# A change to a kernel

A Trainium2 kernel in raw Bass. Each change is traced through the code before it is run; then its result is given, and at the end why.

## The inputs

From the reference program:

~~~python
D_MODEL = 2048
BATCH = 1
SEQ = 256
DEPTH = 1
CHUNK = 64
HEAD_DIM = 64
A_Q_HEADS = D_MODEL // 2 // HEAD_DIM
A_KV_HEADS = A_Q_HEADS // 8
A_GROUP = A_Q_HEADS // A_KV_HEADS
A_WINDOW = 128
A_WINDOW_CHUNKS = A_WINDOW // CHUNK
B_HEADS = D_MODEL // 2 // HEAD_DIM
B_LEFT_CHUNKS = 8
B_REL_CLIP = 256
T5_BUCKETS = 32
T5_MAX_DIST = 128
D_FF = -(-8 * D_MODEL // (3 * 256)) * 256
A_QW = A_Q_HEADS * HEAD_DIM
A_KVW = A_KV_HEADS * HEAD_DIM
B_W = B_HEADS * HEAD_DIM
IN_COLS = A_QW + 2 * A_KVW + 3 * B_W + 2 * D_MODEL
EPS = 1e-6
NEG = -1e30
kernel_name = 'hybrid_swa_sink_chunk_relbias_block'
_drawn_inputs = setup_inputs
def setup_inputs(seed: int = 0) -> dict:
    key = jax.random.key(seed)
    ks = jax.random.split(key, 17)
    def nrm(k, shape, scale):
        return jax.random.normal(k, shape, jnp.float32) * scale
    return {
        'x': nrm(ks[0], (BATCH, SEQ, D_MODEL), 1.0),
        'norm_mix_g': 1.0 + nrm(ks[1], (DEPTH, D_MODEL), 0.02),
        'w_in': nrm(ks[2], (DEPTH, D_MODEL, IN_COLS), D_MODEL ** -0.5),
        'q_norm_a': 1.0 + nrm(ks[3], (DEPTH, HEAD_DIM), 0.02),
        'k_norm_a': 1.0 + nrm(ks[4], (DEPTH, HEAD_DIM), 0.02),
        'sink_a': nrm(ks[5], (DEPTH, A_Q_HEADS), 1.0),
        't5_bias': nrm(ks[6], (T5_BUCKETS, A_Q_HEADS), 0.3),
        'q_norm_b': 1.0 + nrm(ks[7], (DEPTH, HEAD_DIM), 0.02),
        'k_norm_b': 1.0 + nrm(ks[8], (DEPTH, HEAD_DIM), 0.02),
        'rel_bias_b': nrm(ks[9], (DEPTH, B_HEADS, 2 * B_REL_CLIP + 1), 0.3),
        'w_branch_a': nrm(ks[10], (DEPTH, A_QW, D_MODEL), A_QW ** -0.5),
        'w_branch_b': nrm(ks[11], (DEPTH, B_W, D_MODEL), B_W ** -0.5),
        'w_out': nrm(ks[12], (DEPTH, D_MODEL, D_MODEL), D_MODEL ** -0.5),
        'norm_ffn_g': 1.0 + nrm(ks[13], (DEPTH, D_MODEL), 0.02),
        'w_ffn_gate': nrm(ks[14], (DEPTH, D_MODEL, D_FF), D_MODEL ** -0.5),
        'w_ffn_up': nrm(ks[15], (DEPTH, D_MODEL, D_FF), D_MODEL ** -0.5),
        'w_ffn_down': nrm(ks[16], (DEPTH, D_FF, D_MODEL), D_FF ** -0.5),
    }
def setup_inputs(seed=0):
    import zlib
    import numpy as np
    out = dict(_drawn_inputs(seed))
    spreads = {}
    factors = {'norm_mix_g': 8.0,
     'q_norm_a': 8.0,
     'k_norm_a': 8.0,
     'sink_a': 8.0,
     'q_norm_b': 8.0,
     'k_norm_b': 8.0,
     'norm_ffn_g': 3.788}
    for name, (base, spread) in spreads.items():
        noise = np.random.default_rng([zlib.crc32(name.encode()), seed]).standard_normal(out[name].shape)
        drawn = base * np.exp(spread * noise) if base else spread * noise
        out[name] = __import__('jax').numpy.asarray(drawn.astype(out[name].dtype))
    for name, factor in factors.items():
        out[name] = (out[name] * factor).astype(out[name].dtype)
    return out
~~~

## The kernel

This version passes the check below. Parts that the changes do not touch are left out, as marked.

~~~python
from contextlib import ExitStack
import numpy as np
import concourse.bass as bass
from concourse import mybir
F32 = mybir.dt.float32
F32R = mybir.dt.float32r
ACT = mybir.ActivationFunctionType
ALU = mybir.AluOpType
AX = mybir.AxisListType
P = 128
COLS = 512
GROUP = COLS // P
HD = 64
PIECE_KT = 2
CHUNK_KT = 4
RAW_SLOTS = 4
SPLIT_SLOTS = 4
BIAS_SLOTS = 4
FF_BLOCKS = 4
UNIT_KT = 4
UNIT = UNIT_KT * COLS
HI_SLOTS = 4
LO_SLOTS = 3
QUAD_SLOTS = 6
EPS = 1e-6
NEG = -1e30
REL = 384
SPINS = (6, 6, 12, 4)
ORIGIN = 255
class Job:
    def __init__(self, kind, n, weight, row0, col0, cols, kts, lhs, kt0, pair):
        self.kind = kind
        self.n = n
        self.first = n == 0
        self.weight, self.row0, self.col0, self.cols = weight, row0, col0, cols
        self.kts, self.pieces = kts, kts // PIECE_KT
        self.lhs, self.kt0 = lhs, kt0
        self.pair = pair
        self.piece0 = 0
        self.off = 0
        self.set = None
        self.slot = 0
        self.done = 0
        self.prev = self.before = None
# ... lines 45 to 56 left out
        j.before = stepped(a.before, b.before, i, False)
# ... lines 58 to 63 left out
    def job(kind, n, weight, row0, col0, cols, kts, lhs, kt0, pair=None):
        if pair is None:
            pair = turn[0]
            turn[0] ^= 1
        jobs.append(Job(kind, n, weight, row0, col0, cols, kts, lhs, kt0, pair))
        return jobs[-1]
# ... lines 70 to 96 left out
        j.before = last_of.get(j.pair)
# ... lines 98 to 100 left out
            sets += 1
    at = 0
    for start, width, count in loops:
        segments.append(jobs[at:start])
        segments.append((jobs[start:start + width], jobs[start + width:start + 2 * width], count))
        at = start + width * count
    segments.append(jobs[at:])
    return jobs, segments
class Unit:
    def __init__(self, panel, name, raw, kt0):
        self.panel, self.name, self.raw, self.kt0 = panel, name, raw, kt0
        self.index = self.hi = self.lo = 0
class Panel:
    def __init__(self, n, kind, col, kts, prev):
        self.n, self.kind, self.col, self.kts, self.prev = n, kind, col, kts, prev
        self.block = self.block_slot = self.row = self.down = 0
        self.unit, self.order = {}, []
        self.slot, self.landed = {}, {}
    def add_unit(self, name, raw, kt0):
        self.unit[name] = Unit(self, name, raw, kt0)
    def add_products(self):
        for name, raw in (("M1", "11"), ("M5", "11"), ("M6", "11"), ("M2", "21"), ("M7", "12"), ("M3", "22"),
                          ("M4", "21")):
            self.add_unit(name, raw, 0)
        rest = self.kts // UNIT_KT - 2
        for half in range(2):
            for i in range(rest):
                name = f"N{2 * half + i}"
                self.add_unit(name, name, (2 + i) * UNIT_KT)
    def index(self, *names):
        return max(self.unit[name].index for name in names if name in self.unit)
    @property
    def a_done(self):
        return self.index("M2", "N0", "N1")
    @property
    def b_done(self):
        return self.index("M4", "N0", "N1")
    @property
    def c_done(self):
        return self.index("M3", "N2", "N3")
class Load:
    def __init__(self, panel, name, half, kt0):
        self.panel, self.name, self.half, self.kt0 = panel, name, half, kt0
        self.slot, self.freed = 0, None
FIRST_ORDER = ("O0", "M1", "O1", "M5", "O2", "M6", "O3", "M2", "M7", "N0", "M3", "N1", "M4")
ORDER = ("M1", "N2-", "M5", "N3-", "M6", "M2", "M7", "N0", "M3", "N1", "M4")
SHORT_ORDER = ("M1", "N2-", "M5", "N3-", "M6", "M2", "M7", "M3", "N0", "M4")
def plan_panels(kt, ff_cols, d_cols, first_index):
    last_out = Panel(-1, "out", d_cols - 1, kt, None)
    for i in range(kt // UNIT_KT):
        last_out.add_unit(f"O{i}", f"O{i}", i * UNIT_KT)
    panels = []
    def panel(kind, col, kts):
        panels.append(Panel(len(panels), kind, col, kts, panels[-1] if panels else None))
        panels[-1].add_products()
        return panels[-1]
    down = 0
    for block, ff in enumerate(range(0, ff_cols, FF_BLOCKS)):
        k = min(FF_BLOCKS, ff_cols - ff)
        for i in range(k):
            p = panel("gu", ff + i, kt)
            p.block, p.block_slot = block, i
        for m in range(d_cols // 2):
            p = panel("down", m, k * GROUP)
            p.block, p.row, p.down = block, ff * GROUP, down
            down += 1
    index = first_index
    for p in panels:
        short = p.kind == "down" and p.col == 0 and p.kts < kt
        for name in SHORT_ORDER if short else ORDER if p.n else FIRST_ORDER:
            owner = p.prev if name[-1] == "-" else last_out if name[0] == "O" else p
            if name[0:2] in owner.unit:
                p.order.append(owner.unit[name[0:2]])
        if p is panels[-1]:
            p.order += [p.unit[name] for name in ("N2", "N3") if name in p.unit]
        for u in p.order:
            u.index = index
            index += 1
    return last_out, panels
def plan_splits(units, first_out, pieces):
    hi = [first_out, pieces - 2, pieces, None]
    lo = [first_out, pieces - 2, pieces]
    for u in units:
        if u.panel.n == 1 and hi[-1] is None:
            hi[-1] = pieces
        u.hi = min((i for i in range(HI_SLOTS) if hi[i] is not None), key=lambda i: hi[i])
        u.lo = min(range(LO_SLOTS), key=lambda i: lo[i])
        u.hi_after, u.lo_after = hi[u.hi], lo[u.lo]
        hi[u.hi] = lo[u.lo] = u.index + 1
def plan_loads(units, first_free):
    loads, held, count = [], [None] * QUAD_SLOTS, [0] * QUAD_SLOTS
    needs = {"M1": ("11",), "M5": ("12",), "M6": ("22",), "M2": ("21",)}
    where = {"11": (0, 0), "12": (1, 0), "21": (0, UNIT_KT), "22": (1, UNIT_KT)}
    for u in units:
# ... lines 195 to 200 left out
    def last_use(load):
        p = load.panel
        return {"11": lambda: p.unit["M4"].index - 0.5, "12": lambda: p.unit["M7"].index,
                "22": lambda: p.index("M3", "M7"), "21": lambda: p.unit["M4"].index}.get(
                    load.name, lambda: p.unit[load.name].index)()
    for load in loads:
# ... lines 207 to 212 left out
        load.panel.slot[load.name] = slot
        load.panel.landed[load.name] = 16 * count[slot]
    return loads
def build(nc, x, norm_mix_g, w_in, q_norm_a, k_norm_a, sink_a, t5_bias, q_norm_b, k_norm_b, rel_bias_b,
          w_branch_a, w_branch_b, w_out, norm_ffn_g, w_ffn_gate, w_ffn_up, w_ffn_down, onehot, out):
    _, S, D = x.shape
    T = S // P
    KT = D // P
    NB = D // COLS
    QA, QB = w_branch_a.shape[1], w_branch_b.shape[1]
    KVA = (w_in.shape[2] - QA - 3 * QB - 2 * D) // 2
    HA = QA // HD
    KVH = KVA // HD
    PAIRS = QA // P
    NATT = 2 * PAIRS
    NH = COLS // HD
    NG = 2 * KT + 4
    HP = P // 2
    assert T == 2 and KVA == P and QA == QB and HA == t5_bias.shape[1] and S == 4 * HD
    jobs, segments = plan(D, QA, KVA, QB)
    PIECES = jobs[-1].piece0 + jobs[-1].pieces
    last_out, panels = plan_panels(KT, w_ffn_gate.shape[2] // COLS, NB, PIECES)
    units = [u for panel in panels for u in panel.order]
    loads = plan_loads(units, [PIECES - 2 * RAW_SLOTS + 2 * slot + 2 for slot in range(RAW_SLOTS)] + [0, 1])
    SETS = 2 + max(j.set for j in jobs if j.set is not None)
    FIRST_OUT = next(j.piece0 for j in jobs if j.kind == "out")
# ... lines 239 to 242 left out
    with ExitStack() as ctx:
        top = [nc.sbuf_base + (-nc.sbuf_base) % 64]
        def take(nbytes):
            offset = top[0]
            top[0] += nbytes + (-nbytes) % 32
            return offset
        def at(name, shape, dt, offset):
            return nc.alloc_sbuf_tensor_at(name, shape, dt, offset=offset)
        def sb(name, shape, dt=F32):
            return at(name, shape, dt, take(int(np.prod(shape[1:])) * 4))
        def sem(name):
            return ctx.enter_context(nc.semaphore(name))
# ... lines 255 to 319 left out
        x_rs = sb("x_rs", [P, T])
        h_ss = sb("h_ss", [P, T, NB])
        h_sum = sb("h_sum", [P, T])
        h_ms = sb("h_ms", [P, T])
        h_rs = sb("h_rs", [P, T])
# ... lines 325 to 335 left out
        table = nc.dram_tensor("bias_table_a", [HA, REL], F32, kind="Internal").ap()
        bank = [ctx.enter_context(nc.psum_tensor(f"bank{i}", [P, COLS], F32)) for i in range(8)]
        S_BANK, T_BANK = 4, 6
# ... lines 339 to 360 left out
        x_rs_ready = sem("x_rs_ready")
        h_ss_ready = sem("h_ss_ready")
        h_sum_ready = sem("h_sum_ready")
        h_rs_ready = sem("h_rs_ready")
        x_turned = sem("x_turned")
# ... lines 366 to 397 left out
        sum_ready = sem("sum_ready")
# ... lines 399 to 427 left out
        def evacuated(j):
            return {"qk": lambda: (heads_ready, j.set + 1), "kv": lambda: (heads_ready, j.set + 1),
                    "v": lambda: (v_ready, j.n + 1), "ga": lambda: (ga_ready, j.n + 1),
                    "gb": lambda: (gb_open, T * (j.n + 1)), "ba": lambda: (branch_a_gated, T * (j.n + 1)),
                    "bb": lambda: (branch_b_gated, T * (j.n + 1)), "out": lambda: (h_ready, j.n + 1)}[j.kind]()
        def staged_for(j):
            return {"qk": lambda: (heads_normed, j.set + 1), "kv": lambda: (heads_normed, j.set + 1),
                    "bb": lambda: (merged, j.n + 1), "out": lambda: (h_ready, j.n + 1)}[j.kind]()
        def set_read(j):
            return {"qk": lambda: (qk_ready, T * (j.set + 1)), "kv": lambda: (qk_ready, T * (j.set + 1)),
                    "bb": lambda: (mT_ready, T * (j.n + 1)), "out": lambda: (scaled_ready, j.n + 1)}[j.kind]()
        def columns(j):
            return bass.ds(j.n * COLS, COLS) if not isinstance(j.n, int) else slice(j.n * COLS, (j.n + 1) * COLS)
        def columns_of(n):
            return slice(n * COLS, (n + 1) * COLS)
        def downs_before(panel):
            return len([p for p in panels if p.kind == "down" and p.n < panel.n])
        def hidden_turned(panel):
            return T * panel.col - panel.block - (panel.block_slot > 0)
        def groups(n):
            return bass.ds(n * GROUP, GROUP) if not isinstance(n, int) else slice(n * GROUP, (n + 1) * GROUP)
        def tokens(t):
            return slice(t * P, (t + 1) * P)
        def by_group(tile):
            return tile.rearrange("p (k s) -> p k s", k=GROUP)
        def scores_of(tile, e, t):
            return tile[:, e, 0:2 * P] if t else tile[:, e, 2 * P:3 * P]
        def att_step(j, k, ahead):
            a = j.piece0 + k - ATT_PIECE0 - ahead
            return a if a >= 0 and isinstance(j.off, int) else -1
        def run(engine, do_job):
            for segment in segments:
                if isinstance(segment, list):
                    for j in segment:
                        do_job(j)
                else:
                    first, second, count = segment
                    with engine.Fori(0, count) as i:
                        for a, b in zip(first, second):
                            do_job(stepped(a, b, i))
        def sums(panel, name):
            return {"P": 3 * panel.n + 1, "R": 3 * panel.n + 2, "Z": 3 * panel.n + 3}[name]
        def a_bank(panel):
            return bank[0]
        def b_bank(panel):
            return bank[1]
        def c_bank(panel):
            return bank[2 + 2 * ((panel.n + 1) % 2)]
        def e_bank(panel):
            return bank[3 + 2 * ((panel.n + 1) % 2)]
        block = ctx.enter_context(nc.Block())
        @block.sync
        def _(sp):
            x_view = x[0].rearrange("(t p) d -> p t d", p=P)
            out_view = out[0].rearrange("(t p) d -> p t d", p=P)
            def load_chunk(j, q):
                c = j.piece0 // 2 + q
                slot = c % RAW_SLOTS
                if c >= RAW_SLOTS:
                    sp.wait_ge(lo_ready, 2 * (c - RAW_SLOTS) + 2 + j.off)
                w = weights[j.weight]
                rows = slice(j.row0 + q * CHUNK_KT * P, j.row0 + (q + 1) * CHUNK_KT * P)
                src = w[0, rows, bass.ds(j.col0, j.cols)].rearrange("(k p) n -> p k n", p=P)
                dst = raw[:, slot, 0:CHUNK_KT * j.cols].rearrange("p (k n) -> p k n", n=j.cols)
                sp.dma_start(dst, src).then_inc(landed[slot], 16)
            def load_first(j, k):
                width = PIECE_KT * P
                cs = slice(k * width, (k + 1) * width)
                sp.dma_start(x_rows[:, :, cs], x_view[:, :, cs]).then_inc(x_landed[k], 16)
                src = weights[j.weight][0, cs, bass.ds(j.col0, j.cols)].rearrange("(k p) n -> p k n", p=P)
                dst = raw[:, k // 2, k % 2 * PIECE_KT * COLS:(k % 2 + 1) * PIECE_KT * COLS]
                sp.dma_start(dst.rearrange("p (k n) -> p k n", n=COLS), src).then_inc(first_landed[k], 16)
# ... lines 500 to 557 left out
            last_gu = [panel for panel in panels if panel.kind == "gu"][-1]
            sp.wait_ge(piece_used, last_gu.index("M3", "M7") + 1)
            sp.wait_ge(out_added0, 16 * (last.down - last.col))
            sp.wait_ge(out_added1, 16 * (last.down - last.col))
# ... lines 562 to 571 left out
        def _(pool):
            steps = [0]
            def in_order(ins):
                steps[0] += 1
                ins.then_inc(pool_step, 1)
                pool.wait_ge(pool_step, steps[0])
# ... lines 578 to 588 left out
            def rsqrt(dst, mean, sums, n, width, ready):
                in_order(nc.gpsimd.tensor_scalar(mean, sums, 1.0 / n, EPS, ALU.mult, ALU.add))
                nc.gpsimd.tensor_tensor(dst, mean, minus_half[:, 0:width], ALU.pow).then_inc(ready, 1)
            pool.wait_ge(x_ss_ready, T)
# ... lines 593 to 602 left out
            def store_h(n):
                cs = columns_of(n)
                pool.wait_ge(h_ready, n + 1)
                pool.dma_start(out_view[:, :, cs], h[:, :, cs]).then_inc(h_stored, 16)
            for n in range(NB - 1):
                store_h(n)
            def sum_q(panel):
                pool.wait_ge(quad_landed[panel.slot["22"]], panel.landed["22"])
                pool.wait_ge(sum_ready, sums(panel, "P"))
                pool.dma_start(quad[panel.slot["12"]][:], quad[panel.slot["22"]][:],
                               accum_op=ALU.add).then_inc(q_summed, 16)
            def add_out(panel, half):
                evacuated, added = ((evacuated0, out_added0), (evacuated1, out_added1))[half]
                cs = slice((2 * panel.col + half) * COLS, (2 * panel.col + half + 1) * COLS)
                pool.wait_ge(evacuated, T * (panel.down + 1))
                pool.dma_start(out_view[:, :, cs], evac[:], accum_op=ALU.add).then_inc(added, 16)
            for panel in panels:
                sum_q(panel)
                if panel.n == 0:
                    store_h(NB - 1)
                    pool.wait_ge(h_sum_ready, 1)
                    rsqrt(h_rs[:], h_ms[:], h_sum[:], D, T, h_rs_ready)
                    pool.wait_ge(h_stored, 16 * NB)
                if panel.prev is not None and panel.prev.kind == "down":
                    add_out(panel.prev, 0)
                    add_out(panel.prev, 1)
        @block.scalar
        def _(act):
            A = nc.scalar.activation
            def split_hi(j, k):
                p = j.piece0 + k
                c = p // 2
                if j.prev is None:
                    act.wait_ge(first_landed[p], 16)
                else:
                    act.wait_ge(landed[c % RAW_SLOTS], 16 * (c // RAW_SLOTS) + 2 * j.off)
                if p >= SPLIT_SLOTS:
                    act.wait_ge(piece_used, p - SPLIT_SLOTS + 1 + j.off)
                w = PIECE_KT * j.cols
                A(w_hi[:, p % SPLIT_SLOTS, 0:w], raw[:, c % RAW_SLOTS, (p % 2) * w:(p % 2 + 1) * w],
                  ACT.Copy).then_inc(hi_ready, 1)
            def out_of_psum(j, dst, cols, func=ACT.Copy, scale=x_rs):
                for t in range(T):
                    ins = A(dst(t), bank[2 * j.pair + t][:, cols], func, scale=scale[:, t:t + 1])
                return ins
            def gained_to_hi(i):
                act.wait_ge(x_turned, i + 1)
                for c in range(2):
                    kt = 2 * i + c
                    ins = A(xT_hi[:, kt, :], bank[4 + i % 4][:, c * S:(c + 1) * S], ACT.Copy, scale=g_col[:, kt:kt + 1])
                ins.then_inc(x_hi_ready, 1)
            def scaled_to_hi(n):
                act.wait_ge(scaled_ready, n + 1)
                ts = 1 if n == 0 else T
                A(xT_hi[:, groups(n), :].rearrange("p k (t s) -> p t k s", t=T)[:, 0:ts],
                  staged[:].rearrange("p t (k s) -> p t k s", k=GROUP)[:, 0:ts], ACT.Copy).then_inc(scaled_hi, 1)
            def turned_to_hi(j, dst, at_group):
                act.wait_ge(turned, j.set + 1)
                for t in range(T):
                    A(dst[:, groups(at_group), tokens(t)], bank[T_BANK + t][:].rearrange("p (k s) -> p k s", k=GROUP),
                      ACT.Copy).then_inc(rows_hi, 1)
# ... lines 664 to 681 left out
            def follow(j, k):
# ... lines 683 to 702 left out
                if j.kind == "gb" and k == 3:
                    act.wait_ge(ga_ready, NB)
                    if not j.first:
                        act.wait_ge(merged, j.n)
# ... lines 707 to 712 left out
                if j.kind == "out" and k == 4:
                    act.wait_ge(h_ready, j.n + 1)
                    if j.n:
                        act.wait_ge(h_ss_ready, T * j.n)
                    for t in range(T):
                        A(side_b[:, t, :], h[:, t, columns(j)], ACT.Square,
                          accum_out=h_ss[:, t, j.n:j.n + 1]).then_inc(h_ss_ready, 1)
                if j.kind == "out" and k == 6:
                    scaled_to_hi(j.n)
# ... lines 722 to 726 left out
            def exp_scores(i):
                s = i % 2
                act.wait_ge(top_ready, i + 1)
                for e in range(2):
                    for t in range(T):
                        v = scores_of(prob[:, s], e, t)
                        q = 2 * e + t
                        A(v, v, ACT.Exp, bias=minus_top[:, s, q:q + 1],
                          accum_out=row_sum[:, s, q:q + 1]).then_inc(exp_ready, 1)
                A(sink_exp[:, s, :], sink_gap[:, s, :], ACT.Exp).then_inc(exp_ready, 1)
            def copy_probT(i):
                act.wait_ge(prob_turned, i + 1)
                A(probT[:, i % 2, 0, :], bank[T_BANK][:, 0:3 * P], ACT.Copy).then_inc(probT_ready0, 1)
            def split_o(i):
                act.wait_ge(o_summed, i + 1)
                A(oT_hi[:, (i % 2) * PAIRS + i // 2, :], bank[T_BANK][:, 0:S], ACT.Copy).then_inc(o_hi, 1)
# ... lines 743 to 765 left out
            def unit_hi(u):
                panel, slot = u.panel, u.panel.slot[u.raw]
                if u.name in ("M5", "M6", "M4"):
                    act.wait_ge(sum_ready, sums(panel, {"M5": "P", "M6": "R", "M4": "Z"}[u.name]))
                elif u.name == "M7":
                    act.wait_ge(q_summed, 16 * (panel.n + 1))
                else:
                    act.wait_ge(quad_landed[slot], panel.landed[u.raw])
                act.wait_ge(piece_used, u.hi_after)
                if u.hi == HI_SLOTS - 1:
                    act.wait_ge(xT_ready, KT // PIECE_KT + NB)
                A(u_hi[u.hi][:], quad[slot][:], ACT.Copy).then_inc(hi_ready, 1)
            def gate_opened(panel, t):
                if t == 0:
                    act.wait_ge(a_summed, panel.n + 1)
                    if panel.col == 0:
                        act.wait_ge(h_rs_ready, 1)
                    else:
                        act.wait_ge(turned, SETS + panel.col)
                    if panel.block and panel.block_slot == 0:
                        act.wait_ge(out_added1, 16 * downs_before(panel))
                else:
                    act.wait_ge(piece_used, panel.b_done + 1)
                A(side_a[:, t, :], (a_bank, b_bank)[t](panel)[:], ACT.Sigmoid, scale=h_rs[:, t:t + 1]).then_inc(gate_open, 1)
# ... lines 790 to 800 left out
                    act.wait_ge(piece_used, panel.b_done + 1)
                else:
                    act.wait_ge(a_summed, panel.n + 1)
                which = ((a_bank, b_bank), (c_bank, e_bank))[half][t]
                A(evac[:, t, :], which(panel)[:], ACT.Copy).then_inc((evacuated0, evacuated1)[half], 1)
            def copy_m5(panel):
                act.wait_ge(piece_used, panel.unit["M5"].index + 1)
                if panel.n:
                    act.wait_ge(e_seeded, panel.n)
                A(m5, by_group(e_bank(panel)[:]), ACT.Copy).then_inc(m5_copied, 1)
            def copy_m1(panel):
                act.wait_ge(piece_used, panel.unit["M1"].index + 1)
                before = panel.prev
                if before is None:
                    act.wait_ge(h_ready, NB - 1)
                elif before.kind == "gu":
                    act.wait_ge(gate_ready, T * (before.col + 1))
                else:
                    act.wait_ge(evacuated0, T * (before.down + 1))
                A(b_bank(panel)[:], a_bank(panel)[:], ACT.Copy).then_inc(m1_copied, 1)
            def hidden_hi(panel):
                act.wait_ge(turned, SETS + panel.col + 1)
                if panel.block_slot == 0:
                    if panel.block:
                        act.wait_ge(fs_ready, panel.block)
                    A(f21, by_group(bank[T_BANK + 1][:]), ACT.Copy).then_inc(f21_ready, 1)
                for t in range(1 if panel.block_slot == 0 else T):
                    A(fT_hi[:, groups(panel.block_slot), tokens(t)], by_group(bank[T_BANK + t][:]),
                      ACT.Copy).then_inc(rows_hi, 1)
            def forms_hi(panel):
                act.wait_ge(fs_summed, panel.block + 1)
                A(fs_hi[:], fs[:], ACT.Copy).then_inc(fs_hi_ready, 1)
            def squares_of(n):
                act.wait_ge(h_ready, n + 1)
                for t in range(T):
                    A(side_b[:, t, :], h[:, t, columns_of(n)], ACT.Square,
                      accum_out=h_ss[:, t, n:n + 1]).then_inc(h_ss_ready, 1)
            def first_unit(u):
                panel = panels[0]
                if u.name == "M6":
                    copy_m1(panel)
                if u.name == "M7":
                    copy_m5(panel)
                unit_hi(u)
                if u.name == "O1":
                    squares_of(NB - 2)
                if u.name == "O2":
                    scaled_to_hi(NB - 2)
                if u.name == "M7":
                    squares_of(NB - 1)
                if u.name == "M3":
                    scaled_to_hi(NB - 1)
            def next_unit(panel, u):
                before = panel.prev
                if u.name == "M6":
                    copy_m1(panel)
                if u.name == "M7":
                    copy_m5(panel)
                unit_hi(u)
                own = u.panel is panel
                if before.kind == "gu":
                    if u.name == "N2" and not own:
                        gate_opened(before, 0)
                    if u.name == "M5":
                        gate_opened(before, 1)
                    if u.name == "N1" or u.name == "M3" and "N1" not in panel.unit:
                        hidden_hi(before)
                    if u.name == "M4" and before.block_slot == 1:
                        forms_hi(before)
                else:
                    if u.name == "N2" and not own:
                        evacuate(before, 0, 0)
                    if u.name == "M5":
                        evacuate(before, 0, 1)
                    if u.name == "M4":
                        evacuate(before, 1, 0)
                        evacuate(before, 1, 1)
            for u in panels[0].order:
                first_unit(u)
            for panel in panels[1:]:
                for u in panel.order:
                    next_unit(panel, u)
        @block.vector
        def _(dve):
            V = nc.vector
            steps = [0]
            def in_order(ins):
                steps[0] += 1
                ins.then_inc(dve_step, 1)
                dve.wait_ge(dve_step, steps[0])
            def split_lo(j, k):
                p = j.piece0 + k
                dve.wait_ge(hi_ready, p + 1 + j.off)
                w = PIECE_KT * j.cols
                V.tensor_tensor(w_lo[:, p % SPLIT_SLOTS, 0:w],
                                raw[:, p // 2 % RAW_SLOTS, (p % 2) * w:(p % 2 + 1) * w],
                                w_hi[:, p % SPLIT_SLOTS, 0:w].bitcast(F32), ALU.subtract).then_inc(lo_ready, 1)
            def gained_to_lo(i):
                dve.wait_ge(x_hi_ready, i + 1)
                for c in range(2):
                    kt = 2 * i + c
                    ins = V.scalar_tensor_tensor(xT_lo[:, kt, :], bank[4 + i % 4][:, c * S:(c + 1) * S],
                                                 g_col[:, kt:kt + 1], xT_hi[:, kt, :].bitcast(F32),
                                                 ALU.mult, ALU.subtract)
                ins.then_inc(xT_ready, 1)
            def scale_h(n, sets):
                dve.wait_ge(turned, sets)
                if n:
                    dve.wait_ge(xT_ready, KT // PIECE_KT + n)
                g0 = KT + n * GROUP
                for t in range(T):
                    ins = V.tensor_tensor(by_group(staged[:, t, :]), by_group(bank[T_BANK + t][:]),
                                          g_col[:, g0:g0 + GROUP, None].to_broadcast([P, GROUP, P]), ALU.mult)
                ins.then_inc(scaled_ready, 1)
            def scaled_to_lo(n):
                dve.wait_ge(scaled_hi, n + 1)
                turn = "p k (t s) -> p t k s"
                ts = 1 if n == 0 else T
                V.tensor_tensor(xT_lo[:, groups(n), :].rearrange(turn, t=T)[:, 0:ts],
                                staged[:].rearrange("p t (k s) -> p t k s", k=GROUP)[:, 0:ts],
                                xT_hi[:, groups(n), :].bitcast(F32).rearrange(turn, t=T)[:, 0:ts],
                                ALU.subtract).then_inc(xT_ready, 1)
            def turned_to_lo(dst_hi, dst_lo, at_group, sets_before, ready):
                for t in range(T):
                    dve.wait_ge(rows_hi, T * sets_before + t + 1)
                    V.tensor_tensor(dst_lo[:, groups(at_group), tokens(t)],
                                    bank[T_BANK + t][:].rearrange("p (k s) -> p k s", k=GROUP),
                                    dst_hi[:, groups(at_group), tokens(t)].bitcast(F32),
                                    ALU.subtract).then_inc(ready, 1)
            def head_view(tile, nh):
                return tile[:, :, 0:nh * HD].rearrange("p t (h d) -> p t h d", d=HD)
            def add_to_h(j, ready):
                for t in range(T):
                    ins = V.tensor_tensor(h[:, t, columns(j)], bank[2 * j.pair + t][:], h[:, t, columns(j)], ALU.add)
                ins.then_inc(ready, 1)
            def follow(j, k):
                if k == 3 and j.kind in ("ba", "bb", "out"):
                    dve.wait_ge(piece_used, j.piece0 + j.pieces + j.off)
                if j.kind in ("qk", "kv"):
                    nh = NH if j.kind == "qk" else KVH
                    heads = head_view(side_a, nh)
                    if k == 3:
                        dve.wait_ge(heads_ready, j.set + 1)
                        in_order(V.tensor_tensor(head_view(side_b, nh), heads, heads, ALU.mult))
                        if j.set:
                            dve.wait_ge(q_rs_ready, j.set)
                        V.tensor_reduce(q_ss[:, 0:T * nh], head_view(side_b, nh), AX.X, ALU.add)\
                            .then_inc(q_ss_ready, 1)
                    if k == 4:
# ... lines 950 to 967 left out
                if j.kind == "bb" and k == 3:
# ... lines 969 to 973 left out
                    dve.wait_ge(turned, j.set)
                    V.tensor_tensor(staged[:], side_a[:], side_b[:], ALU.add).then_inc(merged, 1)
                if j.kind == "bb" and k == 5:
                    turned_to_lo(mT_hi, mT_lo, j.n, j.n, mT_ready)
                if j.kind == "out":
# ... lines 979 to 983 left out
                    if k == 6:
# ... lines 985 to 988 left out
                        if j.n == 1:
                            V.tensor_tensor(by_group(xs[:, 0, :]), x21, by_group(staged[:, 1, :]), ALU.subtract)
                            in_order(V.scalar_tensor_tensor(xs[:, 1, :], xs[:, 2, :], -1.0, staged[:, 1, :],
                                                            ALU.mult, ALU.subtract))
                            V.tensor_tensor(xs[:, 3, :], xs[:, 1, :], staged[:, 0, :], ALU.add).then_inc(xs_summed, 1)
                    if k == 7 and j.n == 1:
                        dve.wait_ge(xs_hi_ready, 1)
                        V.tensor_tensor(xs_lo[:], xs[:], xs_hi[:].bitcast(F32), ALU.subtract).then_inc(xs_ready, 1)
            def softmax_top(i):
# ... lines 998 to 1004 left out
                for e in range(2):
                    for t in range(T):
# ... lines 1007 to 1010 left out
                        ins = V.tensor_tensor_reduce(out=scores_of(prob[:, s], e, t), in0=scores, in1=tile, scale=1.0,
                                                     scalar=start, op0=ALU.add, op1=ALU.max,
                                                     accum_out=top_logit[:, s, q:q + 1])
                ins.then_inc(scores_read, 1)
# ... lines 1015 to 1022 left out
            def softmax_scale(i):
                s = i % 2
                dve.wait_ge(exp_ready, 5 * (i + 1))
                in_order(V.tensor_tensor(denom[:, s, :], row_sum[:, s, :], sink_exp[:, s, :], ALU.add))
                in_order(V.reciprocal(inv[:, s, :], denom[:, s, :]))
                for e in range(2):
                    for t in range(T):
                        v = scores_of(prob[:, s], e, t)
                        V.tensor_scalar(v, v, inv[:, s, 2 * e + t:2 * e + t + 1], None, ALU.mult)\
                            .then_inc(prob_ready, 1)
            def copy_probT(i):
                dve.wait_ge(prob_turned, i + 1)
                V.tensor_copy(probT[:, i % 2, 1, :], bank[T_BANK + 1][:, 0:3 * P]).then_inc(probT_ready1, 1)
            def split_o(i):
                dve.wait_ge(o_hi, i + 1)
                at_kt = (i % 2) * PAIRS + i // 2
                V.tensor_tensor(oT_lo[:, at_kt, :], bank[T_BANK][:, 0:S], oT_hi[:, at_kt, :].bitcast(F32),
                                ALU.subtract).then_inc(o_ready, 1)
# ... lines 1041 to 1077 left out
            def unit_lo(u):
                dve.wait_ge(hi_ready, u.index + 1)
                dve.wait_ge(piece_used, u.lo_after)
                V.tensor_tensor(u_lo[u.lo][:], quad[u.panel.slot[u.raw]][:], u_hi[u.hi][:].bitcast(F32),
                                ALU.subtract).then_inc(lo_ready, 1)
            def sum_p(panel):
                dve.wait_ge(quad_landed[panel.slot["12"]], panel.landed["12"])
                dst = quad[panel.slot["11"]][:]
                V.tensor_tensor(dst, dst, quad[panel.slot["12"]][:], ALU.add).then_inc(sum_ready, 1)
            def sum_r(panel):
                dve.wait_ge(quad_landed[panel.slot["22"]], panel.landed["22"])
                dst = quad[panel.slot["11"]][:]
                V.tensor_tensor(dst, dst, quad[panel.slot["22"]][:], ALU.add).then_inc(sum_ready, 1)
            def sum_z(panel):
                dst = quad[panel.slot["21"]][:]
                V.tensor_tensor(dst, dst, quad[panel.slot["11"]][:], ALU.add).then_inc(sum_ready, 1)
            def seed_c(panel):
                dve.wait_ge(piece_used, panel.unit["M6"].index + 1)
                two_back = panel.prev.prev if panel.prev is not None else None
                if panel.n == 1:
                    dve.wait_ge(h_ready, NB)
                if two_back is not None and two_back.kind == "down":
                    dve.wait_ge(evacuated1, T * (two_back.down + 1))
                dve.wait_ge(m5_copied, panel.n + 1)
                V.tensor_tensor(by_group(c_bank(panel)[:]), m5, by_group(b_bank(panel)[:]),
                                ALU.subtract).then_inc(c_seeded, 1)
            def seed_e(panel):
                dve.wait_ge(piece_used, panel.unit["M7"].index + 1)
                V.tensor_tensor(by_group(e_bank(panel)[:]), m5, by_group(b_bank(panel)[:]),
                                ALU.subtract).then_inc(e_seeded, 1)
            def gated(panel, t):
                dve.wait_ge(gate_open, T * panel.col + t + 1)
                V.scalar_tensor_tensor(side_a[:, t, :], (a_bank, b_bank)[t](panel)[:], h_rs[:, t:t + 1], side_a[:, t, :],
                                       ALU.mult, ALU.mult).then_inc(gate_ready, 1)
            def hidden(panel, t):
                if t:
                    dve.wait_ge(piece_used, panel.c_done + 1)
                else:
                    dve.wait_ge(c_summed, panel.n + 1)
                dve.wait_ge(gate_ready, T * panel.col + t + 1)
                V.scalar_tensor_tensor(side_a[:, t, :], (c_bank, e_bank)[t](panel)[:], h_rs[:, t:t + 1],
                                       side_a[:, t, :], ALU.mult, ALU.mult).then_inc(hidden_ready, 1)
            def hidden_lo(panel):
                top = [bank[T_BANK + t][:] for t in range(T)]
                first = panel.block_slot == 0
                dve.wait_ge(rows_hi, T * NB + hidden_turned(panel) + (1 if first else T))
                if first:
                    if panel.block == 0:
                        dve.wait_ge(h_stored, 16 * NB)
                    dve.wait_ge(f21_ready, panel.block + 1)
                    in_order(V.tensor_tensor(by_group(fs[:, 2, :]), by_group(top[0]), f21, ALU.subtract))
                if panel.block_slot == 1:
                    V.tensor_tensor(by_group(fs[:, 0, :]), f21, by_group(top[1]), ALU.subtract)
                    in_order(V.scalar_tensor_tensor(fs[:, 1, :], fs[:, 2, :], -1.0, top[1], ALU.mult, ALU.subtract))
                    V.tensor_tensor(fs[:, 3, :], fs[:, 1, :], top[0], ALU.add).then_inc(fs_summed, 1)
                for t in range(1 if first else T):
                    V.tensor_tensor(fT_lo[:, groups(panel.block_slot), tokens(t)], by_group(top[t]),
                                    fT_hi[:, groups(panel.block_slot), tokens(t)].bitcast(F32),
                                    ALU.subtract).then_inc(fT_ready, 1)
            def forms_lo(panel):
                dve.wait_ge(fs_hi_ready, panel.block + 1)
                V.tensor_tensor(fs_lo[:], fs[:], fs_hi[:].bitcast(F32), ALU.subtract).then_inc(fs_ready, 1)
            def add_last_to_h():
                dve.wait_ge(piece_used, last_out.unit[f"O{KT // UNIT_KT - 1}"].index + 1)
                for t in range(T):
                    cs = columns_of(NB - 1)
                    ins = V.tensor_tensor(h[:, t, cs], bank[2 + t][:], h[:, t, cs], ALU.add)
                ins.then_inc(h_ready, 1)
            def first_unit(u):
                panel = panels[0]
                unit_lo(u)
                if u.name == "M1":
                    sum_p(panel)
                if u.name == "O1":
                    dve.wait_ge(piece_used, PIECES)
                    add_to_h(jobs[-1], h_ready)
                if u.name == "M5":
                    sum_r(panel)
                    scale_h(NB - 2, SETS - 1)
                if u.name == "O2":
                    scaled_to_lo(NB - 2)
                if u.name == "M7":
                    seed_c(panel)
                    add_last_to_h()
                if u.name == "N0":
                    scale_h(NB - 1, SETS)
                    dve.wait_ge(h_ss_ready, T * NB)
                    V.tensor_reduce(h_sum[:], h_ss[:], AX.X, ALU.add).then_inc(h_sum_ready, 1)
                if u.name == "M3":
                    seed_e(panel)
                    scaled_to_lo(NB - 1)
                if u.name == "N1":
                    sum_z(panel)
            def next_unit(panel, u):
                before = panel.prev
                gu = before.kind == "gu"
                own = u.panel is panel
                unit_lo(u)
                if u.name == "M1":
                    sum_p(panel)
                    if gu:
                        gated(before, 0)
                if u.name == "M5" and gu:
                    gated(before, 1)
                if u.name == "N3" and not own or u.name == "M5" and "N3" not in before.unit:
                    sum_r(panel)
                if u.name == "M2":
                    sum_z(panel)
                    if gu:
                        hidden(before, 0)
                if u.name == "M7":
                    if gu:
                        hidden(before, 1)
                    seed_c(panel)
                if u.name == "M3":
                    seed_e(panel)
                if gu and (u.name == "N1" or u.name == "M3" and "N1" not in panel.unit):
                    hidden_lo(before)
                if u.name == "M4" and gu and before.block_slot == 1:
                    forms_lo(before)
            for u in panels[0].order:
                first_unit(u)
            for panel in panels[1:]:
                for u in panel.order:
                    next_unit(panel, u)
            def add_part(half, t):
                which = ((a_bank, b_bank), (c_bank, e_bank))[half][t]
                dst = part[:, t, half * COLS:(half + 1) * COLS]
                V.tensor_tensor(dst, which(panels[-1])[:], dst, ALU.add).then_inc(tail_ready, 1)
            dve.wait_ge(part_landed, 16)
            dve.wait_ge(piece_used, max(panels[-1].a_done, panels[-1].b_done) + 1)
            add_part(0, 0)
            add_part(0, 1)
            dve.wait_ge(c_summed, panels[-1].n + 1)
            add_part(1, 0)
            dve.wait_ge(piece_used, panels[-1].c_done + 1)
            add_part(1, 1)
        @block.tensor
        def _(pe):
            M = nc.tensor.matmul
            turn = nc.tensor.transpose
            def turn_x(i):
                pe.wait_ge(x_landed[i], 16)
                if i >= 4:
                    pe.wait_ge(xT_ready, i - 3)
                for c in range(2):
                    for t in range(T):
                        col = (2 * i + c) * P
                        ins = turn(bank[4 + i % 4][:, c * S + t * P:c * S + (t + 1) * P], x_rows[:, t, col:col + P],
                                   ident[:])
                ins.then_inc(x_turned, 1)
            def spin(n):
                for _ in range(n):
                    turn(bank[7][:, 0:P], ident[:], ident[:])
            def turn_set(j):
                pe.wait_ge(*staged_for(j))
                src = h[:, :, columns(j)] if j.kind == "out" else staged
                for t in range(T):
                    for g in range(KVH if j.kind == "kv" else GROUP):
                        ins = turn(bank[T_BANK + t][:, g * P:(g + 1) * P], src[:, t, g * P:(g + 1) * P], ident[:])
                ins.then_inc(turned, 1)
# ... lines 1239 to 1252 left out
            def turn_probs(i):
                pe.wait_ge(prob_ready, 4 * (i + 1))
                if i:
                    pe.wait_ge(o_ready, i)
                for e in range(2):
                    for c in range(3):
                        cs = slice(c * P, (c + 1) * P)
                        ins = turn(bank[T_BANK + e][:, cs], prob[:, i % 2, e, cs], ident[:])
                ins.then_inc(prob_turned, 1)
# ... lines 1262 to 1276 left out
            def operand_ready(j, kt):
                g = kt // GROUP
                if j.kind == "ba" and j.first and g == 0:
                    pe.wait_ge(o_ready, NATT)
                if j.kind == "out" and j.first:
                    pe.wait_ge(mT_ready, T * (g + 1))
# ... lines 1283 to 1335 left out
            def product(u, dst, a_hi, a_lo, start):
                hi, lo = u_hi[u.hi], u_lo[u.lo]
                for k in range(UNIT_KT):
                    w = slice(k * COLS, (k + 1) * COLS)
                    M(dst[:], a_hi(k), hi[:, w], start=start and k == 0, stop=False, skip_group_check=True)
                    M(dst[:], a_lo(k), hi[:, w], start=False, stop=False, skip_group_check=True)
                    ins = M(dst[:], a_hi(k), lo[:, w], start=False, stop=k == UNIT_KT - 1, skip_group_check=True)
                return ins
            def rows_of(tiles, kt0, t):
                hi, lo = tiles
                return (lambda k: hi[:, kt0 + k, tokens(t)]), (lambda k: lo[:, kt0 + k, tokens(t)])
            def own(panel, kt0, t):
                return rows_of(flhs[panel.kind][0:2], kt0, t)
            def combined(panel, f):
                hi, lo = flhs[panel.kind][2:4]
                return (lambda k: hi[:, f, k * P:(k + 1) * P]), (lambda k: lo[:, f, k * P:(k + 1) * P])
            def left_ready(panel, group):
                if panel.kind == "gu":
                    pe.wait_ge(xT_ready, KT // PIECE_KT + group + 1)
                else:
                    pe.wait_ge(fT_ready, T * (panel.row // GROUP + group + 1) - panel.block - 1)
            def turn_hidden(panel):
                pe.wait_ge(hidden_ready, T * (panel.col + 1))
                if panel.col:
                    pe.wait_ge(fT_ready, hidden_turned(panel))
                    pe.wait_ge(f21_ready, panel.block + (panel.block_slot > 0))
                else:
                    pe.wait_ge(scaled_ready, NB)
                for t in range(T):
                    for g in range(GROUP):
                        ins = turn(bank[T_BANK + t][:, g * P:(g + 1) * P], side_a[:, t, g * P:(g + 1) * P], ident[:])
                ins.then_inc(turned, 1)
            def turn_h(n):
                pe.wait_ge(h_ready, n + 1)
                pe.wait_ge(scaled_ready, n)
                for t in range(T):
                    for g in range(GROUP):
                        c0 = n * COLS + g * P
                        ins = turn(bank[T_BANK + t][:, g * P:(g + 1) * P], h[:, t, c0:c0 + P], ident[:])
                ins.then_inc(turned, 1)
            def out_unit(u):
                pe.wait_ge(lo_ready, u.index + 1)
                if u.kt0 == 0:
                    pe.wait_ge(h_ready, NB - 2)
                for t in range(T):
                    ins = product(u, bank[2 + t], *rows_of((mT_hi, mT_lo), u.kt0, t), u.kt0 == 0)
                ins.then_inc(piece_used, 1)
            def unit(u):
                panel = u.panel
                before = panel.prev
                pe.wait_ge(lo_ready, u.index + 1)
                if u.name == "M1":
                    if before is None:
                        pe.wait_ge(h_ready, NB - 1)
                    elif before.kind == "gu":
                        pe.wait_ge(gate_ready, T * before.col + 1)
# ... lines 1392 to 1394 left out
                    ins = product(u, a_bank(panel), *own(panel, 0, 0), True)
                if u.name == "M5":
                    two_back = before.prev if before is not None else None
                    if panel.n == 1:
                        pe.wait_ge(h_ready, NB)
                    if two_back is not None and two_back.kind == "gu":
                        pe.wait_ge(hidden_ready, T * (two_back.col + 1))
# ... lines 1402 to 1407 left out
                    ins = product(u, e_bank(panel), *combined(panel, 0), True)
                if u.name == "M6":
                    pe.wait_ge(m1_copied, panel.n + 1)
                    ins = product(u, b_bank(panel), *combined(panel, 1), False)
                if u.name == "M2":
                    left_ready(panel, 1)
                    ins = product(u, a_bank(panel), *own(panel, UNIT_KT, 0), False)
                if u.name == "M7":
                    pe.wait_ge(c_seeded, panel.n + 1)
                    ins = product(u, b_bank(panel), *combined(panel, 2), False)
                if u.name == "M3":
                    pe.wait_ge(c_seeded, panel.n + 1)
                    ins = product(u, c_bank(panel), *combined(panel, 3), False)
                if u.name == "M4":
                    pe.wait_ge(e_seeded, panel.n + 1)
                    ins = product(u, b_bank(panel), *own(panel, UNIT_KT, 1), False)
                if u.name in ("N0", "N1", "N2", "N3"):
                    left_ready(panel, u.kt0 // GROUP)
                    top, bottom = (a_bank, b_bank) if u.name in ("N0", "N1") else (c_bank, e_bank)
                    ins = product(u, top(panel), *own(panel, u.kt0, 0), False)
                    if u.index == panel.a_done:
# ... lines 1429 to 1434 left out
            for u in panels[0].order:
                if u.name[0] == "O":
                    out_unit(u)
                else:
                    unit(u)
                if u.name == "M1":
                    turn_h(NB - 2)
                if u.name == "M2":
                    turn_h(NB - 1)
            for panel in panels[1:]:
                for u in panel.order:
                    unit(u)
                    if u.name == "M2" and panel.prev.kind == "gu":
                        turn_hidden(panel.prev)
_INS = ["x", "norm_mix_g", "w_in", "q_norm_a", "k_norm_a", "sink_a", "t5_bias", "q_norm_b", "k_norm_b", "rel_bias_b",
        "w_branch_a", "w_branch_b", "w_out", "norm_ffn_g", "w_ffn_gate", "w_ffn_up", "w_ffn_down"]
def t5_one_hot(buckets=32, max_dist=128):
    rel = np.arange(REL) - ORIGIN
    nb = buckets // 2
    exact = nb // 2
    n = np.abs(rel)
    large = exact + (np.log(np.maximum(n, 1) / exact) / np.log(max_dist / exact) * (nb - exact)).astype(np.int32)
    bucket = (rel > 0) * nb + np.where(n < exact, n, np.minimum(large, nb - 1))
    return (np.arange(buckets)[:, None] == bucket[None, :]).astype(np.float32)
def kernel(**inputs):
# ... lines 1460 to 1463 left out
    for name in _INS + ["onehot"]:
        a = t5_one_hot() if name == "onehot" else np.ascontiguousarray(inputs[name])
        arrays[f"in_{name}"] = a
        args.append(nc.dram_tensor(f"in_{name}", a.shape, mybir.dt.from_np(a.dtype), kind="ExternalInput").ap())
    out = nc.dram_tensor("out", inputs["x"].shape, F32, kind="ExternalOutput").ap()
# ... lines 1469 to 1472 left out
~~~

## The check

Each version is built for the chip and then run in the instruction-level simulator with its race detector on. The run must end, and the outputs must be finite and agree with the reference within bounds. A version can fail by a data race, a semaphore race, a deadlock, NaN or inf, wrong values, a read of memory that it has not written, or a refusal by the build. The simulator fills memory that was never written with NaN and refuses most reads of bytes that still belong to an earlier tile. The race detector takes semaphore waits and drains, with what follows from them, as order. Queue order serves between TensorE's matmuls and transposes, except in the row-tile case below; on another engine it does not order a compute instruction's write after an earlier compute instruction's read, whatever the distance. It also counts as data races, when nothing orders them, two engines on one PSUM bank and 32-partition quadrant, reads included; two matmuls from different row tiles of one tiling mode into one bank and quadrant; and two Pool instructions in which different Q7 cores both read or both write the same 16 partitions, the cores being counted from each operand's start partition. A wait on an engine's compute instruction covers its earlier compute instructions. Most reads of SBUF or PSUM bytes last written under another tensor's name are refused, padding included.

## Change 1, to the kernel above

~~~diff
--- before.py
+++ after.py
@@ -142,7 +142,7 @@
     def __init__(self, panel, name, half, kt0):
         self.panel, self.name, self.half, self.kt0 = panel, name, half, kt0
         self.slot, self.freed = 0, None
-FIRST_ORDER = ("O0", "M1", "O1", "M5", "O2", "M6", "O3", "M2", "M7", "N0", "M3", "N1", "M4")
+FIRST_ORDER = ("O0", "O1", "M1", "O2", "M5", "O3", "M6", "M2", "M7", "N0", "M3", "N1", "M4")
 ORDER = ("M1", "N2-", "M5", "N3-", "M6", "M2", "M7", "N0", "M3", "N1", "M4")
 SHORT_ORDER = ("M1", "N2-", "M5", "N3-", "M6", "M2", "M7", "M3", "N0", "M4")
 def plan_panels(kt, ff_cols, d_cols, first_index):
@@ -842,11 +842,11 @@
                 if u.name == "M7":
                     copy_m5(panel)
                 unit_hi(u)
-                if u.name == "O1":
+                if u.name == "M1":
                     squares_of(NB - 2)
-                if u.name == "O2":
+                if u.name == "M6":
                     scaled_to_hi(NB - 2)
-                if u.name == "M7":
+                if u.name == "N0":
                     squares_of(NB - 1)
                 if u.name == "M3":
                     scaled_to_hi(NB - 1)
@@ -1146,28 +1146,30 @@
             def first_unit(u):
                 panel = panels[0]
                 unit_lo(u)
-                if u.name == "M1":
-                    sum_p(panel)
                 if u.name == "O1":
                     dve.wait_ge(piece_used, PIECES)
                     add_to_h(jobs[-1], h_ready)
+                if u.name == "M1":
+                    sum_p(panel)
+                if u.name == "O2":
+                    sum_r(panel)
                 if u.name == "M5":
-                    sum_r(panel)
                     scale_h(NB - 2, SETS - 1)
-                if u.name == "O2":
+                if u.name == "M6":
                     scaled_to_lo(NB - 2)
+                if u.name == "M2":
+                    add_last_to_h()
                 if u.name == "M7":
                     seed_c(panel)
-                    add_last_to_h()
                 if u.name == "N0":
                     scale_h(NB - 1, SETS)
-                    dve.wait_ge(h_ss_ready, T * NB)
-                    V.tensor_reduce(h_sum[:], h_ss[:], AX.X, ALU.add).then_inc(h_sum_ready, 1)
                 if u.name == "M3":
                     seed_e(panel)
                     scaled_to_lo(NB - 1)
-                if u.name == "N1":
                     sum_z(panel)
+                if u.name == "M4":
+                    dve.wait_ge(h_ss_ready, T * NB)
+                    V.tensor_reduce(h_sum[:], h_ss[:], AX.X, ALU.add).then_inc(h_sum_ready, 1)
             def next_unit(panel, u):
                 before = panel.prev
                 gu = before.kind == "gu"
~~~

### Trace

1. The diff, hunk by hunk.
 - `FIRST_ORDER` becomes O0, O1, M1, O2, M5, O3, M6, M2, M7, N0, M3, N1, M4. It drives unit indices, hi/lo slots, load order and the ACT, DVE and PE walks of panel 0.
 - ACT `first_unit`: `squares_of(NB - 2)` moves to M1, `scaled_to_hi(NB - 2)` to M6, `squares_of(NB - 1)` to N0. These touch `h`, `side_b`, `h_ss`, `xT_hi`.
 - DVE `first_unit`: `sum_r` moves from M5 to O2, `scaled_to_lo(NB - 2)` to M6, `add_last_to_h` to M2, `sum_z` to M3, the `h_sum` reduce to M4. These touch `quad`, `sum_ready`, `xT_lo`, banks 2 and 3, `h`, `h_sum`.

2. Sizes: KT = 16, NB = 4, T = 2. Counted from PIECES, the indices are O0 0, O1 1, M1 2, O2 3, M5 4, O3 5, M6 6, M2 7, M7 8, N0 9, M3 10, N1 11, M4 12.

3. Could the reordered h work deadlock? DVE at O1 waits `piece_used` ≥ PIECES and brings `h_ready` to 3. PE M1 waits `h_ready` ≥ NB - 1 = 3, which is then met. `turn_h(2)` follows M1, so `scale_h(2)` at M5 is fed; ACT's `scaled_to_hi(2)` at M6 and DVE's `scaled_to_lo(2)` at M6 follow. N0 needs `xT_ready` ≥ 8 + 3 = 11, reached there. No cycle appears.

4. Is the last column ordered? `add_last_to_h` at M2 waits `piece_used` for O3 (index 5), issued on PE before M6. It makes `h_ready` 4; PE's `turn_h(3)` after M2 waits for 4. `scale_h(3)` at N0 gives `scaled_ready` 4, ACT converts at M3, DVE subtracts at M3, and N1 gets `xT_ready` 12. `seed_c` at M7 waits M6 and `m5_copied`; its ACT producer `copy_m5` precedes M7's `unit_hi`. This closes.

5. `h_sum` at M4 waits `h_ss_ready` ≥ 8; ACT issues `squares_of(3)` at N0, well before. Pool's `h_sum_ready` wait comes after `sum_q`, so it is fed. `sum_z` at M3 writes quad 21 after `unit_lo(M2)`, whose `hi_ready` wait covers ACT's M2 read; M4's hi waits `sum_ready` ≥ 3. Closed for ACT.

6. Does `sum_r` at O2 respect the readers of quad "11"? M1, M5 and M6 are all built from raw "11". `unit_hi` gives M5 the wait `sums(panel, "P")` = 1 and M6 the wait `"R"` = 2. So M5 must see 11 + 12, before 22 is added. Formerly `sum_r` followed `unit_lo(M5)`, which waits `hi_ready` ≥ M5's index + 1, so ACT's M5 copy was complete before the overwrite, and `unit_lo(M5)` was issued before it.

7. Now DVE runs `unit_lo(M1)`, `sum_p`, `unit_lo(O2)`, `sum_r`, `unit_lo(M5)`. `sum_r` waits only `quad_landed[panel.slot["22"]]`. The preceding `unit_lo(O2)` waits `hi_ready` ≥ PIECES + 4, which covers ACT's O2 copy but not M5's at PIECES + 5. ACT issues M5's copy next, after `sum_ready` ≥ 1 and slot reuse.

8. Could another wait order them? M5's hi slot is slot 1, last used by O1: `piece_used` ≥ PIECES + 2, which reaches back only to `unit_lo(O1)` on DVE. It does not reach `sum_r`. In the other direction, nothing before `sum_r` depends on M5's copy; the quad "22" load's release lines are left out, but M5 is not among the earlier users of a slot it could take over. ACT's read of quad "11" and DVE's write of it are unordered.

9. A second gap: `sum_p` and `sum_r` both write quad "11". Formerly M5's chain (`sum_ready` to ACT, `hi_ready` back) stood between. O2's copy does not wait on `sum_ready`, so `sum_r` reads `sum_p`'s result on the same engine with no semaphore. The Trainium skill's VectorE page says the drain between two Vector instructions does not make a same-engine read-after-write safe.

10. Values too: `unit_lo(M5)` always reads R, so M5's hi + lo rebuilds 11 + 12 + 22 (up to lo rounding) rather than P. The combined product would come out wrong.

11. Ranking: the unordered quad "11" accesses are met on every schedule while panel 0 is being split, well before any output comparison; the wrong M5 operand comes behind them. The forecast is a data race.

Verdict before the run: it fails with a data race (chance of passing: 3 in 100).

### Result

The version failed with a data race.

~~~text
RaceCondition: Single-core race (core 0)
READ(quad0_54) without proper synchronization with prior op WRITE(quad0_54) which is DVE instruction #580, but this READ is only synchronized with DVE instructions through #578.
Prior Instruction I-3506 : DVE TensorTensor wait:S[quad_landed2]>=16 out=[dt.float32@quad0_54_set:[[2048, 128], [1, 2048]]] in=[dt.float32@quad0_54_set:[[2048, 128], [1, 2048]], dt.float32@quad2_56_set:[[2048, 128], [1, 2048]]] op=AluOpType.add  update:S[sum_ready]++1
Current Instruction I-3511 : DVE TensorTensor wait:S[quad_landed4]>=32 out=[dt.float32@quad0_54_set:[[2048, 128], [1, 2048]]] in=[dt.float32@quad0_54_set:[[2048, 128], [1, 2048]], dt.float32@quad4_58_set:[[2048, 128], [1, 2048]]] op=AluOpType.add  update:S[sum_ready]++1
~~~

## Trying a fix

Step 9 found it: I-3506 is `sum_p` (DVE #580), I-3511 is `sum_r` reading `quad0_54`, with DVE synchronized only through #578. Returning `sum_r` behind `unit_lo(M5)` also cures steps 6 to 8 and 10; an added wait at O2 could not.

~~~diff
--- before.py
+++ after.py
@@ -1152,7 +1152,6 @@
                 if u.name == "M1":
                     sum_p(panel)
-                if u.name == "O2":
+                if u.name == "M5":
                     sum_r(panel)
-                if u.name == "M5":
                     scale_h(NB - 2, SETS - 1)
                 if u.name == "M6":
~~~

`unit_lo(M5)` waits for ACT's M5 copy, which waited `sum_ready` ≥ 1, so `sum_p` and ACT's M5 copy are complete before `sum_r`; `unit_lo(M5)` itself is issued before it. M6 still gets `sum_ready` 2, and its return orders `sum_r` before `sum_z` at M3. No count changes. The 22 load needs only early slot releases, so no cycle shows. The moved h work recounts cleanly; left-out load waits remain the main risk, a modest one. Chance of passing: 88 in 100.

The patched version passed the check.

The run confirms that the addition in place is ordered and that the moved h work passes alongside it; the patched version was not run on a chip. It cures the fault by undoing one line's move. What it gives up is starting `sum_r` at O2, three units before M6 needs it. The code shows another place, not run: a branch for O3, behind M5's readers and before `unit_lo(M6)`. The remaining moves were tested only together.

## Why change 1 failed

The deciding rule comes from the check: queue order on VectorE does not order a read after an earlier write, so a sum in place needs a wait that reaches the previous sum, or an explicit drain. Before the change, `hi_ready` for M5 supplied it, since ACT copies M5 only after `sums(panel, "P")`. O2's copy needs no `sum_ready`.

On a chip, `unit_lo(O2)` stands between the two adds, and the VectorE page reports that one intervening op removed the measured staleness, so this pair alone is doubtful there. The move still harms: `sum_r` is issued before `unit_lo(M5)`, so M5 can be built from 11 + 12 + 22 instead of 11 + 12 (not run).

The trace in hindsight. Step 9 decided it: it names the reported pair and the missing `sum_ready` link. Step 7 leads with ACT's M5 read against `sum_r`, a real unordered pair but not the one reported. Step 9 cites the drain warning without the page's remark that one intervening Vector op removed the staleness; `unit_lo(O2)` is such an op. Step 10 says M5 "always reads R"; no wait orders `unit_lo(M5)` after `sum_r`, so only issue order supports "always". Step 8's hi slot 1 and PIECES + 2 recount correctly, but its release remark rests on left-out lines. The patched version lacks the faults of steps 7 and 10, and its run settles the deadlock doubts of steps 3 to 5.

To carry over. When an in-place VectorE sum is moved to another unit of an interleaved order, check that some wait or explicit drain before it still reaches the previous sum, directly or through another engine, and that every reader of the old contents is still ordered first.
